# A change to a kernel

A Trainium2 kernel in Tile. Each change is traced through the code before it is run; then its result is given, and at the end why.

## The inputs

From the reference program:

~~~python
D_MODEL = 1024
BATCH = 1
SEQ = 1024
DEPTH = 2
DEC_BATCH = 8
DEC_SEQ = 1
PAST_LEN = 8192
PAGE_SIZE = 128
N_META = 16
N_MIXERS = 2
N_SSD_LAYERS = (DEPTH + 1) // 2
N_LRU_LAYERS = DEPTH // 2
CONV_WIDTH = 4
EPS = 1e-6
SSD_EXPAND = 2
D_INNER = SSD_EXPAND * D_MODEL
SSD_HEAD_DIM = 64
SSD_HEADS = D_INNER // SSD_HEAD_DIM
SSD_GROUPS = 8
SSD_HPG = SSD_HEADS // SSD_GROUPS
SSD_STATE = 128
SSD_CHUNK = 128
SSD_CONV_DIM = D_INNER + 2 * SSD_GROUPS * SSD_STATE
SSD_IN_DIM = D_INNER + SSD_CONV_DIM + SSD_HEADS
D_RNN = D_MODEL
LRU_BLOCKS = 8
LRU_BLOCK_W = D_RNN // LRU_BLOCKS
LRU_C = 8.0
D_FF = 4 * D_MODEL
kernel_name = "hybrid_ssd_rglru_decode_step"
~~~

The reference program's inputs, by name, type and shape:

~~~text
x_prompt: float32 [1, 1024, 1024]
x_sample: float32 [8, 1, 1024]
state_ssd_conv: float32 [1, 8, 3, 4096]
state_ssd_h: float32 [1, 8, 32, 64, 128]
state_lru_conv: float32 [1, 8, 3, 1024]
state_lru_h: float32 [1, 8, 1024]
meta_tokens: float32 [16, 1024]
norm_mix_pre: float32 [2, 1024]
norm_mix_post: float32 [2, 1024]
norm_ffn_pre: float32 [2, 1024]
norm_ffn_post: float32 [2, 1024]
ssd_w_in: float32 [1, 1024, 6176]
ssd_conv_w: float32 [1, 4, 4096]
ssd_conv_b: float32 [1, 4096]
ssd_dt_bias: float32 [1, 32]
ssd_a_log: float32 [1, 32]
ssd_d: float32 [1, 32]
ssd_norm: float32 [1, 2048]
ssd_w_out: float32 [1, 2048, 1024]
lru_w_in: float32 [1, 1024, 2048]
lru_b_in: float32 [1, 2048]
lru_conv_w: float32 [1, 4, 1024]
lru_conv_b: float32 [1, 1024]
lru_w_a: float32 [1, 8, 128, 128]
lru_b_a: float32 [1, 1024]
lru_w_x: float32 [1, 8, 128, 128]
lru_b_x: float32 [1, 1024]
lru_lambda: float32 [1, 1024]
lru_w_out: float32 [1, 1024, 1024]
lru_b_out: float32 [1, 1024]
ffn_w1: float32 [2, 1024, 4096]
ffn_w2: float32 [2, 4096, 1024]
~~~

## The kernel

This version passes the check below. Parts that the changes do not touch are left out, as marked.

~~~python
from contextlib import ExitStack
import numpy as np
import concourse.bass as bass
import concourse.tile as tile
from concourse import mybir
from concourse._compat import with_exitstack
from concourse.masks import make_identity
F32 = mybir.dt.float32
F16 = mybir.dt.float16
I32 = mybir.dt.int32
AF = mybir.ActivationFunctionType
OP = mybir.AluOpType
AX = mybir.AxisListType
PSUM = bass.MemoryType.PSUM
DRAM = bass.MemoryType.DRAM
RED = bass.bass_isa.ReduceOp
EXPSET = "natural_log_exp_and_others"
P = 128
# ... lines 19 to 23 left out
T = 1050
# ... lines 25 to 28 left out
G = 8
# ... lines 30 to 37 left out
SSMALL = [("cw", 128), ("cb", 32), ("dsk", 16), ("dtb", 32), ("alog", 32), ("hpair", 16), ("hpar", 128)]
# ... lines 39 to 49 left out
    def tile(self, shape, dt, name=None):
        n = 1
        for x in shape[1:]:
            n *= x
        for f in self.free:
            t, o = f
            if o + n <= t.shape[-1]:
                f[1] = o + n
                v = t[:shape[0], o:o + n]
                return v if len(shape) == 2 else v.rearrange("p (a b) -> p a b", a=shape[1])
        raise ValueError("no room")
# ... lines 61 to 88 left out
class Body:
# ... lines 90 to 102 left out
    def tab(self, *args, **kw):
        if self.last_tab is None or self.nc.scalar.hold:
            self.last_tab = self.nc.scalar.activation(*args, **kw)
        else:
            with self.tc.issue_after(self.last_tab.ins):
                self.last_tab = self.nc.scalar.activation(*args, **kw)
# ... lines 109 to 114 left out
    def setup(self):
        nc, tc, ctx = self.nc, self.tc, self.ctx
        self.const = ctx.enter_context(tc.tile_pool(name="const", bufs=1))
        self.tiny = ctx.enter_context(tc.tile_pool(name="tiny", bufs=3))
        self.upool = ctx.enter_context(tc.tile_pool(name="u", bufs=1))
        self.ws = ctx.enter_context(tc.tile_pool(name="ws", bufs=2))
        self.wh = ctx.enter_context(tc.tile_pool(name="wh", bufs=5))
        self.dram = ctx.enter_context(tc.tile_pool(name="dram", bufs=1, space=DRAM))
        self.psp = ctx.enter_context(tc.tile_pool(name="ps", bufs=1, space=PSUM))
        c = self.const
        self.table(EXPSET)
        self.ysctx = ExitStack()
        self.yspool = self.ysctx.enter_context(tc.tile_pool(name="yspool", bufs=1))
        self.v = {}
        for pool, parts, name in ((c, SMALL, "small"), (self.yspool, SSMALL, "ssmall")):
            off, n = offsets(parts)
            t = pool.tile([P, n], F32, name=name)
            nc.sync.dma_start(t, self.a[name])
            self.v.update({m: t[:, o:o + w] for m, (o, w) in off.items()})
        self.ident = c.tile([P, P], F32, name="ident")
        make_identity(tc.nc, self.ident)
        self.tri = self.yspool.tile([P, P], F32, name="tri")
        nc.gpsimd.memset(self.tri, 1.0)
        nc.gpsimd.affine_select(self.tri, self.tri, pattern=[[1, P]], compare_op=OP.is_ge, fill=0.0,
                                base=0, channel_multiplier=-1)
        self.ones = c.tile([P, P], F32, name="ones")
        nc.vector.memset(self.ones, 1.0)
        self.eps = c.tile([P, 1], F32, name="eps")
        nc.vector.memset(self.eps, EPS)
        gm = c.tile([P, 5], F32, name="gm")
        for i in range(4):
            nc.vector.tensor_reduce(gm[:, i:i + 1], self.v["gpre"][:, 8 * i:8 * i + 8], axis=AX.X, op=OP.max,
                                    apply_absolute_value=True)
        nc.vector.tensor_reduce(gm[:, 4:5], self.v["ng"], axis=AX.X, op=OP.max, apply_absolute_value=True)
        nc.vector.tensor_scalar(gm[:, 0:4], gm[:, 0:4], 32.04, None, op0=OP.mult)
        nc.vector.tensor_scalar(gm[:, 4:5], gm[:, 4:5], 16.01, None, op0=OP.mult)
        gb = c.tile([P, 5], F32, name="gb")
        nc.gpsimd.partition_all_reduce(gb, gm, P, RED.absmax)
        self.gbound = gb
        sg, pg = self.pow2(gb, 5, c, "g")
        self.ginv = c.tile([P, 5], F32, name="ginv")
        nc.vector.tensor_scalar(self.ginv, pg, 2.0 ** -14, None, op0=OP.mult)
        for i in (1, 3):
            nc.vector.tensor_scalar(self.ginv[:, i:i + 1], self.ginv[:, i:i + 1], 4.0, None, op0=OP.mult)
            nc.vector.tensor_scalar(sg[:, i:i + 1], sg[:, i:i + 1], 0.25, None, op0=OP.mult)
        self.gps = c.tile([P, 32], F32, name="gps")
        for i in range(4):
            nc.vector.tensor_scalar(self.gps[:, 8 * i:8 * i + 8], self.v["gpre"][:, 8 * i:8 * i + 8],
                                    sg[:, i:i + 1], None, op0=OP.mult)
        self.ngs = self.yspool.tile([P, 16], F32, name="ngs")
        nc.vector.tensor_scalar(self.ngs, self.v["ng"], sg[:, 4:5], None, op0=OP.mult)
        self.gmx = c.tile([P, 4], F32, name="gmx")
        self.ngate = 0
# ... lines 168 to 173 stand in the diff
        self.xT = [a["x01"][0], a["x01"][1], a["x2"]]
        sp = []
        x = lambda g: [(a["w_ssd_in"][3 * g + s], "a" if g + s else "d") for s in range(2)]
        z = lambda g: [(a["w_ssd_in"][3 * g + 2], "a")]
        sp += x(0) + [(a["w_dt"], "a", 32)]
        for g in range(G - 1):
            sp += x(g + 1) + z(g)
        sp += z(G - 1) + [(a["w_ssd_out"][s], "a") for s in range(8)]
        for l in range(2):
            for b in range(4):
                sp += [(a["w1"][l, 4 * b + s], "H" if b else "h") for s in range(4)]
                for s in range(4):
                    if (l, b) == (0, 2):
                        sp.append((a["w_lru_in"][4 + s], "g"))
                    sp.append((a["w2"][l, 4 * b + s], "S" if b < 3 else "2"))
            if l == 0:
                sp += [(a["w_lru_in"][s], "d") for s in range(4)] + [(a["w_lru_in"][4 + s], "s") for s in range(4)]
                sp += [(a["w_lru_out"][s], "d") for s in range(4)]
        self.specs = sp
        self.ready = []
        self.ahead = 2
        self.h1 = []
        self.nhid = 0
        self.wl = self.wlane()
        self.lanes.append(self.wl)
    def mm(self):
        t = self.mmtags[self.mmi % len(self.mmtags)]
        self.mmi += 1
        return self.psp.tile([P, 512], F32, tag=t, name="mm")
    def pow2(self, b, n, pool, tag):
        nc = self.nc
        q = pool.tile([P, n], F32, tag="q" + tag, name="q" + tag)
        nc.vector.tensor_scalar(q, b, 1e-25, 1e25, op0=OP.max, op1=OP.min)
        p = pool.tile([P, n], F32, tag="p" + tag, name="p" + tag)
        nc.vector.tensor_scalar(p.bitcast(I32), q.bitcast(I32), EXPMASK, None, op0=OP.bitwise_and)
        s = pool.tile([P, n], F32, tag="s" + tag, name="s" + tag)
        nc.vector.tensor_scalar(s.bitcast(I32), p.bitcast(I32), -1.0, POW2SUM, op0=OP.mult, op1=OP.add)
        return s, p
    def load_strip(self, src, cols=SW):
        st = self.ws.tile([P, KT * cols], F32, tag="ws", name="ws")
        self.nc.sync.dma_start(st, src)
        return st
    def strip_scale(self, gmax):
        nc, ty = self.nc, self.tiny
        gb = ty.tile([P, 1], F32, tag="wgb", name="wgb")
        nc.gpsimd.partition_all_reduce(gb, gmax, P, RED.absmax)
        s, p = self.pow2(gb, 1, ty, "w")
        inv = ty.tile([P, 1], F32, tag="winv", name="winv", bufs=8)
        nc.vector.tensor_scalar(inv, p, 2.0 ** -14, None, op0=OP.mult)
        return s, inv, gb
    def split(self, w, st, s, parts):
# ... lines 225 to 227 left out
        for i in range(parts):
            sl = slice(i * step, (i + 1) * step)
            nc.scalar.activation(w[:, 0, sl], st[:, sl], AF.Copy, scale=s[:, i:i + 1])
            yield
            h = step // 2
            for o in (i * step, i * step + h):
                nc.vector.scalar_tensor_tensor(w[:, 1, o:o + h], st[:, o:o + h], s[:, i:i + 1], w[:, 0, o:o + h],
                                               op0=OP.mult, op1=OP.subtract)
    def wconv(self, st, kind, cols=SW):
# ... lines 237 to 256 left out
        else:
# ... lines 258 to 260 left out
            for h in range(2):
                hs = slice(2 * h, 2 * h + 2)
                nc.vector.tensor_reduce(r4[:, hs], st.rearrange("p (k c) -> p k c", k=4)[:, hs], axis=AX.X, op=OP.max,
# ... lines 264 to 274 left out
        if kind in "2S":
# ... lines 276 to 292 left out
    def sums(self, wp, st, s, npair, parts):
# ... lines 294 to 297 left out
        for ks, sk in groups:
            for o, a in ((0, q(0, 0, ks)), (1, q(0, 1, ks)), (2, q(1, 1, ks))):
                hi, lo = wp[:, 0, o, ks], wp[:, 1, o, ks]
                nc.scalar.activation(hi, a, AF.Copy, scale=sk)
                nc.vector.scalar_tensor_tensor(lo, a, sk, hi, op0=OP.mult, op1=OP.subtract)
# ... lines 303 to 305 left out
        tt = nc.gpsimd.tensor_tensor
        for o, a, b, op in ((q(1, 1), q(1, 1), q(1, 0), OP.add), (q(1, 0), q(0, 0), q(1, 0), OP.subtract),
                            (q(0, 0), q(1, 1), q(0, 0), OP.subtract), (q(0, 1), q(0, 1), q(0, 0), OP.subtract)):
            tt(o, a, b, op=op)
# ... lines 310 to 312 left out
    def product(self, ps, i, w, B, T, npair):
        w, wp = w
        S = lambda i, j: lambda s, k: w[:, s, 2 * k + j, P * i:P * i + P]
        A = lambda o: lambda s, k: wp[:, s, o, k]
        lq = {1: A(0), 2: A(1), 3: S(0, 1), 4: A(2), 5: S(1, 1), 6: S(0, 0), 7: S(1, 0)}[i]
# ... lines 318 to 332 left out
    def wlane(self):
# ... lines 334 to 336 left out
        for i in range(len(self.specs)):
            cost = {"H": 2, "S": 2, "g": 0}.get(self.specs[i][1], 1)
# ... lines 339 to 342 left out
            yield from self.wconv(*staged.pop(i))
            yield
    def wneed(self):
        while not self.ready:
            next(self.wl)
        return self.ready.pop(0)
# ... lines 349 to 394 left out
    def rstd(self, sumsq, n, pool, w):
# ... lines 396 to 399 left out
        self.tab(r, ps[:, :w], AF.Ln, bias=self.eps, scale=1.0 / n)
        self.tab(r, r, AF.Exp, scale=-0.5)
# ... lines 402 to 410 left out
    def normed(self, x, ss, i, hi, lo, pool):
# ... lines 412 to 415 left out
        for h in range(2):
# ... lines 417 to 423 left out
            nc.vector.tensor_tensor(lo[:, ks], uf, hi[:, ks], op=OP.subtract)
            yield
    def boundary(self, m, ss, xc, piece, ipost, xdst, ipre, U, pool):
# ... lines 427 to 433 left out
        if ipre is None:
            dst = xdst.rearrange("p (k c) -> p k c", k=KT)[:, :, lo:hi]
            nv = KT if hi < WC[c] else 6
            for k in range(KT):
                if k >= nv:
                    nc.scalar.activation(m[:, k], m[:, k], AF.Copy, scale=gp[:, k:k + 1])
# ... lines 440 to 506 left out
        self.bndctx = ExitStack()
        self.bnd = self.bndctx.enter_context(self.tc.tile_pool(name="bnd", bufs=1, side="right", reuse_waits="tile"))
    def first_phase(self, strips, act, evac):
        for cc in ((0, 1), (2,)):
            for c in cc:
                while c not in self.udone:
                    self.tick()
            if cc == (2,):
                self.drain()
            for s, w in enumerate(strips):
                for m in range(2):
                    for c in cc:
                        ps = self.mm()
                        self.bundle(ps[:, :WC[c]], w[0], m, act, c)
                        evac(s, w, m, c, ps[:, :WC[c]])
                        self.tick()
        self.bndctx.close()
    def ssd(self):
        nc, tc = self.nc, self.tc
        a, v = self.a, self.v
        alltags = self.mmtags = ["mm0", "mm1", "mm2", "tp", "mm3", "cb", "yo", "st"]
        U = self.upool.tile([P, 2, KT, NV], F16, tag="u", name="U")
        self.uact = lambda k, c: (U[:, 0, k, cols(c)], U[:, 1, k, cols(c)])
        with tc.tile_pool(name="dts", bufs=1) as dts:
            with tc.tile_pool(name="rows", bufs=1, reuse_waits="tile") as rows, \
                    tc.tile_pool(name="tmp", bufs=1, reuse_waits="tile") as tmp:
                self.rows, self.tmp = rows, tmp
                self.conv = {}
                self.zt = {}
                px = self.start(U)
                dtt = Carve([rows.tile([P, 2, T], F32, tag="yf", name="dtt", bufs=2)
                             .rearrange("p t c -> p (t c)") for _ in range(2)])
                dtp = self.dt_phase(U, dts, dtt, self.wneed())
                next(dtp)
                next(dtp)
                next(dtp)
                for _ in px:
                    next(dtp, None)
                pe = self.fill(0)
                for i in range(6):
                    next(pe)
                    if i > 2:
                        next(dtp, None)
                nc.release()
                for _ in dtp:
                    pass
                self.silu_x(0)
                self.table(EXPSET)
                for g in range(G):
                    self.mmtags = ["mm0", "mm1", "mm2", "mm3"]
                    last = g == G - 1
# ... lines 558 to 564 stand in the diff
                        next(slots, None)
                        while pos < span * (si + 1) // nslot:
                            next(pe, None)
                            pos += 1
                    for _ in slots:
                        pass
                    if not last:
                        self.silu_x(g + 1)
                        for _ in pe:
                            pass
                        self.silu_z(g)
                        self.table(EXPSET)
                        self.lanes.append(self.group_norm(g))
                    else:
                        self.mmtags = alltags
                        self.silu_z(g)
                        self.table(EXPSET)
                        self.lanes.append(self.group_norm(g))
                        for _ in pe:
                            pass
                        self.drain()
        self.open_bnd()
        with tc.tile_pool(name="hb", bufs=1, reuse_waits="tile") as hb:
            self.half_b(hb)
        self.ysctx.close()
    def start_x(self, c):
        rows = self.rows
        room = None
        if c == 1:
            x = [rows.tile([P, E + 3], F32, tag="conv", name="xc", bufs=8)[:, :3 * CW] for _ in range(3)]
        else:
            nm, n = ("z", 1) if c else ("yf", 2)
            x = [rows.tile([P, 2, T], F32, tag=nm, name="xc", bufs=n).rearrange("p t c -> p (t c)")]
            if c:
                x.append(rows.tile([P, E + 3], F32, tag="pre", name="xc", bufs=2)[:, :2 * CW])
            else:
                t = rows.tile([P, 2, T], F32, tag=nm, name="xc", bufs=n).rearrange("p t c -> p (t c)")
                x.append(t[:, :2 * CW])
                room = t[:, 2 * CW:].rearrange("p (k c) -> p k c", c=CW)
        src = self.xT[c].rearrange("p (k c) -> p k c", k=KT)
        out = []
        for t in x:
            t = t.rearrange("p (k c) -> p k c", c=CW)
            n = min(t.shape[1], KT - len(out))
            h = (n + 1) // 2 if c == 0 else n
            for o in range(0, n, h):
                e = min(o + h, n)
                self.nc.sync.dma_start(t[:, o:e, :WC[c]], src[:, len(out) + o:len(out) + e])
            out += [t[:, k, :WC[c]] for k in range(n)]
        return out, room
    def start_norm(self, U, c, x, sq, ufs):
        nc, tmp = self.nc, self.tmp
# ... lines 617 to 619 left out
        ss = tmp.tile([P, 4, 128], F32, tag="L", name="ss", bufs=2).rearrange("p h d -> p (h d)")[:, :w]
# ... lines 621 to 627 left out
        r = self.rstd(ss, D, tmp, w)
        yield
        cs = cols(c)
# ... lines 631 to 635 left out
        for h in range(2):
            ks = slice(4 * h, 4 * h + 4)
            nc.scalar.activation(U[:, 0, ks, cs], ufs[h], AF.Copy)
        yield
        for h, eng in enumerate((nc.gpsimd if c == 0 else nc.vector, nc.vector)):
            ks = slice(4 * h, 4 * h + 4)
            eng.tensor_tensor(U[:, 1, ks, cs], ufs[h], U[:, 0, ks, cs], op=OP.subtract)
        yield
    def start(self, U):
        nc, rows, tmp, wl = self.nc, self.rows, self.tmp, self.wl
# ... lines 646 to 648 left out
        sq = [rows.tile([P, E + 3], F32, tag=t, name="sq", bufs=n) for t, n in (("conv", 8), ("pre", 2))]
        sq = [t[:, i * CW:(i + 1) * CW] for t in sq for i in range(3)]
        sq.append(tmp.tile([P, CW], F32, tag="gsq", name="sq", bufs=2))
        uf = tmp.tile([P, 2, 8, 128], F32, tag="h0", name="uf").rearrange("p t b n -> p (t b n)")[:, :4 * CW]
        ufs = [uf.rearrange("p (k c) -> p k c", k=4), room]
        nc.hold(True)
        n0 = self.start_norm(U, 0, x0, sq, ufs)
        next(n0)
        next(wl)
        n1, n2 = (self.start_norm(U, c, self.start_x(c)[0], sq, ufs) for c in (1, 2))
        for x in (n0, wl, n0, wl, n0, wl, n0, wl, wl, n1, wl, px, wl, px, n1, n2, px, n1, n1, n1, wl, px, wl, wl, wl,
                  px, n2, px, n2, n2, n2, wl, wl, px, wl, px, wl):
            next(x)
        nc.hold(False)
        return px
    def dt_phase(self, U, dts, dtt, w):
        nc, v = self.nc, self.v
        w, inv, _ = w
        inv = self.undo(inv, self.ginv[:, 0:1])
        ps = self.mm()
        for t in range(10):
            c0 = 24 + 128 * t if t < 8 else (8 if t == 8 else 0)
            i = 0
            for k in range(KT):
                for l, r in ((0, 0), (1, 0), (0, 1)):
                    nc.tensor.matmul(ps[:, 32 * t:32 * t + 32], U[:, l, k, c0:c0 + 128], w[:, r, k, :],
                                     start=i == 0, stop=i == 23)
                    i += 1
        N = 320
        x = dtt.tile([P, 10, 32], F32, name="dtx")
        nc.vector.scalar_tensor_tensor(x, ps[:, :N].rearrange("p (t h) -> p t h", h=32), inv,
                                       v["dtb"][:, None, :].to_broadcast([P, 10, 32]), op0=OP.mult, op1=OP.add)
        dt = dts.tile([P, 10, 32], F32, name="dt")
        f = lambda t: t.rearrange("p t h -> p (t h)")
        yield
        yield from self.softplus(f(dt), f(x), dtt, N, 2)
        nea = dtt.tile([P, 32], F32, name="nea")
        self.tab(nea, v["alog"], AF.Exp)
        av = dtt.tile([P, 10, 32], F32, name="av")
        nc.vector.scalar_tensor_tensor(av, dt, -1.0, nea[:, None, :].to_broadcast([P, 10, 32]), op0=OP.mult,
                                       op1=OP.mult)
        yield
        yield
        cps = self.mm()
        nc.tensor.matmul(cps[:, :288], self.tri, f(av)[:, :288], start=True, stop=True)
        cs = dts.tile([P, 9, 32], F32, name="cs")
        nc.vector.tensor_copy(f(cs), cps[:, :288])
        cps = self.mm()
        for i in range(3):
            nc.tensor.transpose(cps[:96, 128 * i:128 * i + 128], f(cs)[:, 96 * i:96 * i + 96], self.ident)
# ... lines 699 to 704 stand in the diff
        nc.tensor.matmul(tps[:, :256], self.ones, f(av)[:, :256], start=True, stop=True)
# ... lines 706 to 713 stand in the diff
        self.tab(f(dd), f(dd), AF.Exp)
        dtd = dts.tile([P, 9, 32], F32, name="dtd")
        nc.vector.tensor_tensor(f(dtd), f(dd), f(dt)[:, :288], op=OP.mult)
        yield
        dec = dtt.tile([8, 32], F32, name="dec")
        self.tab(dec, av[:8, 9, :], AF.Exp)
        yield
        fps = self.mm()
        fm = []
        for q, (src, nm) in enumerate(((dt[:8, 9], "dtfm"), (dec, "decfm"))):
            nc.tensor.transpose(fps[:32, 8 * q:8 * q + 8], src, self.ident[:8, :8])
            hb = dtt.tile([32, 16, 8], F32, name=f"hb{q}")
            nc.vector.tensor_tensor(hb, fps[:32, None, 8 * q:8 * q + 8].to_broadcast([32, 16, 8]),
                                    v["hpair"][:32, :, None].to_broadcast([32, 16, 8]), op=OP.mult)
            nc.tensor.matmul(fps[:, 128 + 128 * q:256 + 128 * q], v["hpar"][:32], f(hb), start=True, stop=True)
# ... lines 729 to 735 stand in the diff
        nc.scalar.activation(e, x, AF.Abs)
        self.tab(e, e, AF.Exp, scale=-1.0)
        w = n // parts
        ps = [tuple(t[:, i * w:(i + 1) * w] for t in (out, x, e, d, z)) for i in range(parts)]
        for _, _, e, d, z in ps:
            nc.vector.tensor_scalar(d, e, 2.0, None, op0=OP.add)
        for _, _, e, d, z in ps:
            nc.vector.reciprocal(d, d)
        for _, _, e, d, z in ps:
            nc.vector.tensor_tensor(e, e, d, op=OP.mult)
        for _, _, e, d, z in ps:
            nc.vector.tensor_tensor(z, e, e, op=OP.mult)
        yield
        for _, _, e, d, z in ps:
            nc.vector.tensor_scalar(d, z, 2.0 / 17, None, op0=OP.mult)
        for c in (15, 13, 11, 9, 7, 5, 3, 1):
            for _, _, e, d, z in ps:
                nc.vector.scalar_tensor_tensor(d, d, 2.0 / c, z if c > 1 else e, op0=OP.add, op1=OP.mult)
        for o, x, e, d, z in ps:
            nc.vector.scalar_tensor_tensor(o, x, 0.0, d, op0=OP.max, op1=OP.add)
    def evac_ext(self, pre, ps, c, inv, bias=0.0):
        nc = self.nc
        if c == 0:
            dst = pre[:, 0:32].rearrange("p (b s) -> p b s", s=4)[:, :, 3]
            nc.scalar.activation(dst, ps[:, 0:8], AF.Identity, scale=inv, bias=bias)
            nc.scalar.activation(pre[:, 35:35 + 342], ps[:, 8:350], AF.Identity, scale=inv, bias=bias)
        else:
            n = WC[c]
            o = c * CW + 27
            nc.scalar.activation(pre[:, o:o + n], ps[:, :n], AF.Identity, scale=inv, bias=bias)
    def conv_tile(self, pre, out, w4, b1, cvo):
        nc = self.nc
        nc.scalar.activation(out, pre[:, 3:3 + E], AF.Identity, scale=w4[:, 3:4], bias=b1)
        for k in range(3):
            nc.vector.scalar_tensor_tensor(out, pre[:, k:k + E], w4[:, k:k + 1], out, op0=OP.mult, op1=OP.add)
        nc.gpsimd.tensor_copy(cvo[:, 0:3], pre[:, 1072:1075])
        nc.gpsimd.tensor_copy(cvo[:, 3:27].rearrange("p (b s) -> p b s", s=3),
                              pre[:, 0:32].rearrange("p (b s) -> p b s", s=4)[:, :, 1:4])
    def new_pre(self, state, tag="pre", bufs=2):
        nc = self.nc
        pre = self.rows.tile([P, E + 3], F32, tag=tag, name="pre", bufs=bufs)
        nc.gpsimd.tensor_copy(pre[:, 0:32].rearrange("p (b s) -> p b s", s=4)[:, :, 0:3],
                              state.rearrange("p (b s) -> p b s", s=3))
        nc.gpsimd.memset(pre[:, 32:35], 0.0)
        return pre
    def proj_x(self, g, start=False):
        nc, v = self.nc, self.v
        if start:
            st = self.yspool.tile([P, 4 * T], F16, tag="ysp", name="cst0").bitcast(F32)[:, :96]
            st = st.rearrange("p (j s) -> p j s", j=4)
        else:
            st = self.tmp.tile([P, 4, 24], F32, tag="cst", name="cst", bufs=2)
        nc.sync.dma_start(st, self.a["ssd_cst"][g])
        cvo = self.tmp.tile([P, 4, 27], F32, tag="cvo", name="cvo", bufs=2)
        rows = []
        def tile(j, pre):
            out = self.rows.tile([P, E + 3], F32, tag="conv", name="conv", bufs=8)[:, :E]
            rows.append(out)
            ti = 4 * g + j
            self.conv_tile(pre, out, v["cw"][:, 4 * ti:4 * ti + 4], v["cb"][:, ti:ti + 1], cvo[:, j])
            if j == 3:
                nc.gpsimd.dma_start(self.a["ssd_conv_o"][g], cvo)
        def strip():
            w, inv, _ = self.wneed()
# ... lines 800 to 821 left out
                    pre = self.new_pre(st[:, j])
                    for c in range(3):
                        ps = self.mm()
                        self.bundle(ps[:, :WC[c]], w, m, self.uact, c)
                        self.evac_ext(pre, ps, c, inv)
                        if c == 2:
                            tile(j, pre)
                        self.tick()
                        yield
        self.conv[g] = rows
    def silu_x(self, g):
        for r in self.conv[g]:
            self.tab(r, r, AF.Silu)
    def silu_z(self, g):
        z = self.zt[g][:, :, :NV]
        self.tab(z, z, AF.Silu)
    def proj_z(self, g):
        nc = self.nc
        z = self.rows.tile([P, 2, T], F32, tag="z", name="z", bufs=1)
        self.zt[g] = z
        w, inv, _ = self.wneed()
        inv = self.undo(inv, self.ginv[:, 0:1])
        for m in range(2):
            for c in range(3):
                ps = self.mm()
                self.bundle(ps[:, :WC[c]], w, m, self.uact, c)
                nc.scalar.activation(z[:, m, cols(c)], ps[:, :WC[c]], AF.Copy, scale=inv)
                self.tick()
                yield
    def fill(self, g):
        if g + 1 < G:
            yield from self.proj_x(g + 1)
            yield from self.proj_z(g)
        else:
            yield from self.proj_z(g)
            yield from self.half_a()
    def ssd_group(self, g):
        nc, v, psp, tmp = self.nc, self.v, self.psp, self.tmp
        x0, x1, Bf, Cf = self.conv.pop(g)
        xs = (x0, x1)
        yf = self.rows.tile([P, 2, T], F32, tag="yf", name="yf", bufs=2)
        self.yfs[g] = yf
        hs = slice(4 * g, 4 * g + 4)
        ident, tri = self.ident, self.tri
        S = {}
        hst = [None]
        h0 = tmp.tile([P, 2, 8, 128], F32, tag="h0", name="h0")
        nc.sync.dma_start(h0, self.a["ssd_h0"][g])
        fl = lambda t: t.rearrange("p h d -> p (h d)")
        def dims(i):
# ... lines 872 to 883 stand in the diff
            L = tmp.tile([P, 4, 128], F32, tag="L", name="L", bufs=2)
# ... lines 885 to 908 stand in the diff
            xdt, xdd, L, Bt = S.pop(i)
            st = psp.tile([P, 512], F32, tag="st", name="st")
# ... lines 911 to 947 stand in the diff
                nc.tensor.transpose(tp[:8, 128 * q:128 * q + 128], src[:, 0:32:4], ident)
            row = tmp.tile([8, 2, 128], F32, tag="yt", name="row", bufs=2)
            nc.scalar.activation(row.rearrange("p q n -> p (q n)"), tp[:8, :256], AF.Copy)
            d = self.bcd[g % 2]
            nc.sync.dma_start(d, row)
            bc = self.wh.tile([P, 2, KT * SW], F16, tag="wh", name="bc").rearrange("p s c -> p (s c)").bitcast(F32)
            bc = bc[:, :2048].rearrange("p (b q n) -> p b q n", b=8, q=2)
            nc.sync.dma_start(bc, d[None].to_broadcast([P, 8, 2, 128]))
            S["bc"] = bc
        def sample_a():
            hv = h0.rearrange("p t b n -> p (t b) n")
            dv = self.decfm[:, 2 * g:2 * g + 2].rearrange("p t b -> p (t b)")
            nc.gpsimd.tensor_tensor(hv, hv, dv[:, :, None].to_broadcast([P, 16, 128]), op=OP.mult)
            xd = tmp.tile([P, 2, 8], F32, tag="xds", name="xds")
            for t in range(2):
                nc.vector.tensor_tensor(xd[:, t], xs[t][:, 0:32:4], self.dtfm[:, 2 * g + t], op=OP.mult)
            S["xd"] = xd
            S["ys"] = tmp.tile([P, 2, 8], F32, tag="ys", name="ys")
        def sample_b(b2):
            xd, ys, bc = S["xd"], S["ys"], S["bc"]
            for b in (2 * b2, 2 * b2 + 1):
                Bb, Cb = bc[:, b, 0], bc[:, b, 1]
                for t in range(2):
                    nc.vector.scalar_tensor_tensor(h0[:, t, b], Bb, xd[:, t, b:b + 1], h0[:, t, b], op0=OP.mult, op1=OP.add)
                for t in range(2):
                    nc.vector.scalar_tensor_tensor(Bb, h0[:, t, b], 1.0, Cb, op0=OP.mult, op1=OP.mult,
                                                   accum_out=ys[:, t, b:b + 1])
            if b2 == 3:
                nc.gpsimd.dma_start(self.a["ssd_h_s"][g], h0)
        def sample_c():
            for t in range(2):
                nc.vector.scalar_tensor_tensor(yf[:, t, 0:8], xs[t][:, 0:32:4],
                                               v["dsk"][:, 2 * g + t:2 * g + t + 1], S["ys"][:, t],
# ... lines 981 to 1002 stand in the diff
            if i in (3, 4, 5, 6):
                sample_b(i - 3)
            if i == 8:
                sample_c()
            yield
        nc.gpsimd.dma_start(self.a["ssd_h_p"][g], hst[0])
    def group_norm(self, g):
        nc, tmp = self.nc, self.tmp
        z = self.zt.pop(g)
        yf = self.yfs.pop(g)
        ysp = self.yspool.tile([P, 2, 2, NV], F16, tag="ysp", name="ysp", bufs=1)
        self.ysp = ysp
        sqs = []
        for c in range(3):
            cs = cols(c)
            nc.vector.tensor_tensor(yf[:, :, cs], yf[:, :, cs], z[:, :, cs], op=OP.mult)
            sq = [tmp.tile([P, CW], F32, tag="gsq", name="gsq", bufs=2)[:, :WC[c]] for _ in range(2)]
            for t in range(2):
                nc.scalar.activation(sq[t], yf[:, t, cs], AF.Square)
            nc.gpsimd.tensor_tensor(sq[0], sq[0], sq[1], op=OP.add)
            yield
            yield
            yield
            r = self.rstd(sq[0], 256, tmp, WC[c])
            for t in range(2):
                nc.vector.scalar_tensor_tensor(yf[:, t, cs], yf[:, t, cs], self.ngs[:, 2 * g + t:2 * g + t + 1], r,
                                               op0=OP.mult, op1=OP.mult)
            nc.scalar.activation(ysp[:, :, 0, cs], yf[:, :, cs], AF.Copy)
            nc.vector.tensor_tensor(ysp[:, :, 1, cs], yf[:, :, cs], ysp[:, :, 0, cs], op=OP.subtract)
        if g < G - 1:
            nc.gpsimd.dma_start(self.yd[g], ysp.rearrange("p t s c -> p (t s c)"))
    def half_a(self):
        nc = self.nc
        yA = self.upool.tile([P, 4, 2, 2, NV], F16, tag="u", name="yA")
        for g in range(4):
            nc.sync.dma_start(yA[:, g].rearrange("p t s c -> p (t s c)"), self.yd[g])
        act = lambda k, c: (yA[:, k // 2, k % 2, 0, cols(c)], yA[:, k // 2, k % 2, 1, cols(c)])
        for s in range(4):
            w, inv, _ = self.wneed()
            inv = self.undo(inv, self.ginv[:, 4:5])
            for m in range(2):
                for c in range(3):
                    ps = self.mm()
                    self.bundle(ps[:, :WC[c]], w, m, act, c)
                    ev = self.tmp.tile([P, 4, 128], F32, tag="L", name="ev", bufs=2)
                    ev = ev.rearrange("p h d -> p (h d)")[:, :WC[c]]
                    nc.scalar.activation(ev, ps[:, :WC[c]], AF.Copy, scale=inv)
                    mm = 2 * s + m
                    nc.gpsimd.dma_start(self.mad[c][:, mm * WC[c]:(mm + 1) * WC[c]], ev)
                    self.tick()
                    yield
    def half_b(self, hb):
# ... lines 1055 to 1065 left out
        for s in range(4):
            w, inv, _ = self.wneed()
# ... lines 1068 to 1073 left out
    def ffn(self, l):
# ... lines 1075 to 1082 left out
        for b in range(4):
            H = fp.tile([P, 3, KT, 2, CW], F16, tag="H", name="H")
            rs = {}
            def square(c, s, r):
# ... lines 1087 to 1092 left out
                for j, o, e in parts:
                    nc.vector.tensor_tensor(Hv[:, 1, j, o:e], h[:, j, o:e], Hv[:, 0, j, o:e], op=OP.subtract)
# ... lines 1095 to 1098 left out
            def evac(s, w, m, c, ps):
# ... lines 1100 to 1103 left out
                nc.scalar.activation(r[:, m * n:m * n + n], ps, AF.Relu, scale=w[2])
                if m:
                    square(c, s, rs.pop((s, c))[:, :2 * n])
            if b == 0:
                self.first_phase([self.wneed() for _ in range(3)], act, evac)
# ... lines 1109 to 1120 left out
            else:
                while tl in self.lanes:
                    self.tick()
                for s in range(4):
                    w, _, ti = self.wneed()
                    for c in range(3):
                        z = self.unit(w, self.parts(U, TT, c), c, 4, fp)
                        nc.scalar.activation(z, z, AF.Relu, scale=ti)
                        square(c, s, z)
                        self.tick()
            if b < 3:
                for s in range(4):
                    w, inv, _ = self.wneed()
                    for c in range(3):
# ... lines 1135 to 1137 left out
                        if b == 0:
                            nc.scalar.activation(o, z, AF.Copy, scale=inv)
# ... lines 1140 to 1144 left out
            else:
# ... lines 1146 to 1151 left out
                ws = [self.wneed()[:2] for _ in range(4)]
# ... lines 1153 to 1159 left out
    def t_sums(self, f, t1, t234):
        nc = self.nc
        b12, b11, b22, b21 = (f[:, i] for i in range(4))
        for o, a, op in ((b22, b12, OP.subtract), (b12, b11, OP.subtract), (b11, b22, OP.add), (b21, b11, OP.subtract)):
            nc.gpsimd.tensor_tensor(o, o, a, op=op)
        yield
        for src, hi, lo in ((f[:, 0], t1[:, 0], t1[:, 1]), (f[:, 1:4], t234[:, :, 0], t234[:, :, 1])):
            nc.scalar.activation(hi, src, AF.Copy)
            nc.vector.tensor_tensor(lo, src, hi, op=OP.subtract)
# ... lines 1169 to 1183 left out
    def unit(self, w, BT, c, npair, fp):
        nc = self.nc
        n = WC[c] // 2
        B, T = BT
        pa, pb, pc, pd = (self.mm()[:, :2 * n].rearrange("p (l n) -> p l n", l=2) for _ in range(4))
# ... lines 1189 to 1193 left out
        for i in (1, 6, 5, 7, 3, 4, 2):
# ... lines 1195 to 1198 left out
            if i == 7:
                nc.vector.tensor_tensor(xy, pb, zv[:, 2:3].to_broadcast([P, 2, n]), op=OP.add)
# ... lines 1201 to 1210 left out
    def lru(self):
# ... lines 1212 to 1222 left out
        for _ in self.softplus(spn, ngl, sm, 8):
# ... lines 1224 to 1242 left out
        def strip():
            w, inv, _ = self.wneed()
            return w, self.undo(inv, self.ginv[:, 2:3])
        self.first_phase([strip() for _ in range(3)], act, xr_evac)
# ... lines 1247 to 1249 left out
        def pair_lane():
            gw = E // 4
            for p2 in range(4):
# ... lines 1253 to 1256 left out
                for j in js:
                    wab = lq.tile([P, 2, 128], F32, tag="wab", name="wab", bufs=2)
                    nc.sync.dma_start(wab, a["w_ab"][:, j])
                    for i, (nm, b1) in enumerate((("rr", "lba"), ("ri", "lbx"))):
                        o = lq.tile([P, E], F32, tag=nm, name=nm, bufs=2)
                        for q in range(4):
                            es = slice(q * gw, (q + 1) * gw)
                            ps = self.mm()
                            nc.tensor.matmul(ps[:, :gw], wab[:, i], xr[j][:, es], start=True, stop=True)
                            self.tab(o[:, es], ps[:, :gw], AF.Sigmoid, bias=v[b1][:, j:j + 1])
                        rs[j, i] = o
                    yield
                for j in js:
                    th = lq.tile([P, E], F32, tag="rt", name="rt", bufs=2)
                    rs[j, 2] = th
                    self.tab(th, rs[j, 0], AF.Tanh, scale=a8[:, j:j + 1])
                for j in js:
                    self.tab(rs[j, 0], rs[j, 0], AF.Exp, scale=n8[:, j:j + 1])
# ... lines 1275 to 1281 left out
                for j in js:
                    self.tab(rs[j, 2], rs[j, 2], AF.Sqrt)
                yield
                for j in js:
# ... lines 1286 to 1289 left out
                    hs = h[:, 0:32:4]
                    nc.vector.tensor_tensor(hs, av[:, 0:32:4], v["lh0"][:, 8 * j:8 * j + 8], op=OP.mult)
                    nc.vector.tensor_tensor(hs, hs, bt[:, 0:32:4], op=OP.add)
                    nc.gpsimd.tensor_copy(lc[:, j, 0:1], h[:, E - 1:E])
                    nc.gpsimd.tensor_copy(lc[:, j, 1:9], hs)
# ... lines 1295 to 1316 left out
        sy, py = self.pow2(yb, 1, sm, "y")
        yinv = one("yinv")
        nc.vector.tensor_scalar(yinv, py, 2.0 ** -14, None, op0=OP.mult)
        def y_lane(p2):
# ... lines 1321 to 1323 left out
            for j in js:
                gt = Y[:, j].bitcast(F32).rearrange("p s c -> p (s c)")
                self.tab(gt, gt, AF.Gelu_apprx_tanh)
            yield
            for j in js:
# ... lines 1329 to 1334 left out
                nc.vector.tensor_tensor(Y[:, j, 1], y, Y[:, j, 0], op=OP.subtract)
                yield
        for s in range(4):
            w = strip()
            for m in range(2):
                j = 2 * s + m
                gt = Y[:, j].bitcast(F32).rearrange("p s c -> p (s c)")
                for c in range(3):
                    ps = self.mm()
                    self.bundle(ps[:, :WC[c]], w[0], m, act, c)
                    nc.scalar.activation(gt[:, cols(c)], ps[:, :WC[c]], AF.Identity, scale=w[1],
                                         bias=v["lbin"][:, 8 + j:9 + j])
# ... lines 1347 to 1355 left out
        def evac2(piece, mm, ps, inv, o):
            nc.scalar.activation(o, ps, AF.Identity, scale=inv, bias=v["lbout"][:, mm:mm + 1])
        ws = []
        for s in range(4):
            w, inv, _ = self.wneed()
# ... lines 1361 to 1377 left out
def _layout(i):
# ... lines 1379 to 1413 left out
    parts = dict(gpre=np.concatenate([_fm(x) for x in pre], 1), gpost=np.concatenate([_fm(x) for x in post], 1),
                 ng=_fm(i["ssd_norm"][0]), cw=_fm(i["ssd_conv_w"][0][:, cidx]), cb=_fm(i["ssd_conv_b"][0][cidx]),
# ... lines 1416 to 1426 left out
def _unlayout(r):
# ... lines 1428 to 1441 left out
    hs = r["ssd_h_s"].reshape(G, P, 2, 8, P).transpose(3, 0, 2, 1, 4).reshape(1, 8, 32, 64, P)
    lh = r["lru_h_o"].transpose(2, 1, 0).reshape(9, D)
    out = (y_p, y_s, sp[None, None], hp, lp[None, None], lh[None, 0:1], ss[None], hs, ls[None], lh[None, 1:9])
# ... lines 1445 to 1459 left out
~~~

## The check

Each version is built for the chip and then run in the instruction-level simulator with its race detector on. The run must end, and the outputs must be finite and agree with the reference within bounds. A version can fail by a data race, a semaphore race, a deadlock, NaN or inf, wrong values, a read of memory that it has not written, or a refusal by the build. The simulator fills memory that was never written with NaN and refuses most reads of bytes that still belong to an earlier tile. Tile gives a tile its slot at its first write; tiles of one tag take their slots in the order in which the code first writes them, while other ready work may be reordered; a deadlock over slots is found when the kernel is built.

## Change 1, to the kernel above

~~~diff
--- before.py
+++ after.py
@@ -168,6 +168,7 @@
         self.xd = [[self.dram.tile([P, KT * w], F32, name=f"xd{i}{c}") for c, w in enumerate(WC)] for i in range(3)]
         self.yd = [self.dram.tile([P, 4 * NV], F16, name=f"yd{i}") for i in range(G)]
         self.csd = self.dram.tile([288, P], F32, name="csd")
+        self.esd = self.dram.tile([288, P], F32, name="esd")
         self.bcd = [self.dram.tile([8, 2, P], F32, name=f"bcd{i}") for i in range(2)]
         self.mad = [self.dram.tile([P, KT * w], F32, name=f"mad{c}") for c, w in enumerate(WC)]
         a = self.a
@@ -558,7 +559,7 @@
                     if g:
                         pe = self.fill(g)
                     slots = self.ssd_group(g)
-                    nslot = 13
+                    nslot = 12
                     span = 15 if g else 10
                     pos = 0
                     for si in range(nslot):
@@ -699,6 +700,9 @@
         csr = dtt.tile([96, 3, 128], F32, name="csr")
         nc.scalar.activation(csr, cps[:96, :384].rearrange("p (i c) -> p i c", i=3), AF.Copy)
         nc.sync.dma_start(self.csd.rearrange("(i p) c -> p i c", i=3), csr)
+        esr = dtt.tile([96, 3, 128], F32, name="esr")
+        self.tab(esr, csr, AF.Exp)
+        nc.sync.dma_start(self.esd.rearrange("(i p) c -> p i c", i=3), esr)
         ncs = dts.tile([P, 9, 32], F32, name="ncs")
         nc.vector.tensor_scalar(f(ncs), f(cs), -1.0, None, op0=OP.mult)
         tps = self.mm()
@@ -706,8 +710,6 @@
         nc.tensor.matmul(tps[:, 256:288], self.ones[:16, :], f(av)[:16, 256:288], start=True, stop=True)
         ecd = dts.tile([P, 8, 32], F32, name="ecd")
         self.tab(f(ecd), tps[:, :256], AF.Exp)
-        es = dts.tile([P, 9, 32], F32, name="es")
-        self.tab(f(es), f(cs), AF.Exp)
         dd = dtt.tile([P, 9, 32], F32, name="dd")
         nc.vector.tensor_tensor(f(dd), f(ncs), tps[:, :288], op=OP.add)
         nc.vector.tensor_scalar(f(dd), f(dd), 0.0, None, op0=OP.min)
@@ -729,7 +731,7 @@
             fm.append(dts.tile([P, 16, 8], F32, name=nm))
             nc.vector.tensor_copy(f(fm[q]), fps[:, 128 + 128 * q:256 + 128 * q])
         self.dtfm, self.decfm = fm
-        self.dt, self.cs, self.ncs, self.ecd, self.es, self.dtd = dt, cs, ncs, ecd, es, dtd
+        self.dt, self.ncs, self.ecd, self.dtd = dt, ncs, ecd, dtd
     def softplus(self, out, x, pool, n, parts=1):
         nc = self.nc
         e, d, z = (pool.tile([P, n], F32, name=m) for m in ("spe", "spd", "spz"))
@@ -872,12 +874,12 @@
             if i == 0:
                 return 16, 8, slice(32, 48), 8
             return 128, i - 1, slice(48 + 128 * (i - 1), 176 + 128 * (i - 1)), 24 + 128 * (i - 1)
-        def pe_a(i, cb):
+        def pe_a(i):
             Q, tt, es, _ = dims(i)
-            tp = psp.tile([P, 512], F32, tag="tp", name="tp")
+            tp = psp.tile([P, 512], F32, tag=("tp", "cb")[i % 2], name="tp")
             for t, src in enumerate((x0, x1, Bf)):
                 nc.tensor.transpose(tp[:Q, 128 * t:128 * t + 128], src[:, es], ident)
-            nc.tensor.matmul(cb[:Q, :Q], Bf[:, es], Cf[:, es], start=True, stop=True)
+            nc.tensor.matmul(tp[:Q, 384:384 + Q], Bf[:, es], Cf[:, es], start=True, stop=True)
             return tp
         def spread(i):
             Q, tt, es, _ = dims(i)
@@ -885,24 +887,27 @@
             r = 32 * tt + 4 * g
             nc.sync.dma_start(L[:Q, :, :Q], self.csd[None, r:r + 4, :Q].to_broadcast([Q, 4, Q]))
             S["L", i] = L
-        def ew_a(i, tp, cb):
+            if i:
+                ex = tmp.tile([P, 2, 128], F32, tag="yt", name="ex", bufs=2)
+                for h in range(2):
+                    nc.sync.dma_start(ex[64 * h:64 * h + 64], self.esd[None, r + h:r + 4:2].to_broadcast([64, 2, 128]))
+                S["ex", i] = ex
+        def ew_a(i, tp):
             Q, tt, es, _ = dims(i)
             xdt = tmp.tile([P, 4, 64], F32, tag="xdt", name="xdt", bufs=2)
             xdd = tmp.tile([P, 4, 64], F32, tag="xdd", name="xdd", bufs=2)
             L = S.pop(("L", i))
             for h in range(4):
-                nc.vector.tensor_scalar(L[:Q, h, :Q], L[:Q, h, :Q], self.ncs[:Q, tt, 4 * g + h:4 * g + h + 1], 0.0,
-                                        op0=OP.add, op1=OP.min)
-            self.tab(L[:Q, :, :Q], L[:Q, :, :Q], AF.Exp)
+                self.tab(L[:Q, h, :Q], L[:Q, h, :Q], AF.Exp, bias=self.ncs[:Q, tt, 4 * g + h:4 * g + h + 1])
             tv = tp[:Q, :256].rearrange("p (h d) -> p h d", h=4)
             nc.vector.tensor_tensor(xdt[:Q], tv, self.dt[:Q, tt, hs, None].to_broadcast([Q, 4, 64]), op=OP.mult)
             nc.vector.tensor_tensor(xdd[:Q], tv, self.dtd[:Q, tt, hs, None].to_broadcast([Q, 4, 64]), op=OP.mult)
             Bt = tmp.tile([P, 128], F32, tag="Bt", name="Bt", bufs=2)
             nc.scalar.activation(Bt[:Q], tp[:Q, 256:384], AF.Copy)
             cbm = tmp.tile([P, 128], F32, tag="cbm", name="cbm", bufs=2)
-            nc.vector.tensor_tensor(cbm[:Q, :Q], cb[:Q, :Q], tri[:Q, :Q], op=OP.mult)
-            nc.vector.tensor_tensor(L[:Q, :, :Q], L[:Q, :, :Q], cbm[:Q, None, :Q].to_broadcast([Q, 4, Q]),
-                                    op=OP.mult)
+            nc.vector.tensor_tensor(cbm[:Q, :Q], tp[:Q, 384:384 + Q], tri[:Q, :Q], op=OP.mult)
+            nc.vector.scalar_tensor_tensor(L[:Q, :, :Q], L[:Q, :, :Q], 1.0, cbm[:Q, None, :Q].to_broadcast([Q, 4, Q]),
+                                           op0=OP.min, op1=OP.mult)
             S[i] = xdt, xdd, L, Bt
         def pe_b(i):
             Q, tt, es, _ = dims(i)
@@ -911,37 +916,29 @@
             nc.tensor.matmul(st[:, :256], Bt[:Q], fl(xdd[:Q]), start=True, stop=True)
             yo = psp.tile([P, 512], F32, tag="yo", name="yo")
             if i:
-                nc.tensor.matmul(yo[:, :256], Cf[:, es], fl(hst[0]), start=True, stop=True)
+                for t in range(2):
+                    nc.tensor.matmul(yo[:, 128 * t:128 * t + 128], fl(hst[0][:, 2 * t:2 * t + 2]), Cf[:, es], start=True,
+                                     stop=True)
             for h in range(4):
-                nc.tensor.matmul(yo[:Q, 256 + 64 * h:320 + 64 * h], L[:Q, h, :Q], xdt[:Q, h], start=True, stop=True)
+                p, o = 64 * (h % 2), 256 + 128 * (h // 2)
+                nc.tensor.matmul(yo[p:p + 64, o:o + Q], xdt[:Q, h], L[:Q, h, :Q], start=True, stop=True)
             return st, yo
         def ew_b(i, st, yo):
-            Q, tt, es, _ = dims(i)
+            Q, tt, es, c0 = dims(i)
             hn = tmp.tile([P, 4, 64], F32, tag="hst", name="hst", bufs=2)
-            yt = tmp.tile([P, 256], F32, tag="yt", name="yt", bufs=2)
             if i == 0:
                 nc.vector.tensor_copy(fl(hn), st[:, :256])
-                nc.vector.tensor_copy(yt[:Q], yo[:Q, 256:])
             else:
                 nc.gpsimd.tensor_tensor(hn, hst[0], self.ecd[:, tt, hs, None].to_broadcast([P, 4, 64]), op=OP.mult)
                 nc.vector.tensor_tensor(fl(hn), fl(hn), st[:, :256], op=OP.add)
-                nc.vector.tensor_tensor(yt.rearrange("p (h d) -> p h d", h=4),
-                                        yo[:, :256].rearrange("p (h d) -> p h d", h=4),
-                                        self.es[:, tt, hs, None].to_broadcast([P, 4, 64]), op=OP.mult)
-                nc.vector.tensor_tensor(yt, yt, yo[:, 256:], op=OP.add)
-            hst[0] = hn
-            S["y", i] = yt
-        def pe_c(i, cb):
-            Q = dims(i)[0]
-            yt = S.pop(("y", i))
-            for t in range(2):
-                nc.tensor.transpose(cb[:, 128 + 128 * t:128 + 128 * t + Q], yt[:Q, 128 * t:128 * t + 128],
-                                    ident[:Q, :Q])
-        def ew_c(i, cb):
-            Q, tt, es, c0 = dims(i)
             for t in range(2):
                 nc.vector.scalar_tensor_tensor(yf[:, t, c0:c0 + Q], xs[t][:, es], v["dsk"][:, 2 * g + t:2 * g + t + 1],
-                                               cb[:, 128 + 128 * t:128 + 128 * t + Q], op0=OP.mult, op1=OP.add)
+                                               yo[:, 256 + 128 * t:256 + 128 * t + Q], op0=OP.mult, op1=OP.add)
+            if i:
+                ex = S.pop(("ex", i))
+                nc.vector.tensor_tensor(fl(ex), yo[:, :256], fl(ex), op=OP.mult)
+                nc.gpsimd.tensor_tensor(yf[:, :, c0:c0 + Q], yf[:, :, c0:c0 + Q], ex, op=OP.add)
+            hst[0] = hn
         def sample_bc():
             tp = self.mm()
             for q, src in enumerate((Bf, Cf)):
@@ -981,22 +978,17 @@
                                                op0=OP.mult, op1=OP.add)
         n = 9
         spread(0)
-        for i in range(n + 2):
+        for i in range(n + 1):
             if i + 1 < n:
                 spread(i + 1)
-            cb = psp.tile([P, 512], F32, tag="cb", name="cb")
-            if 0 <= i - 2 < n:
-                pe_c(i - 2, cb)
-            if 0 <= i - 1 < n:
+            if i:
                 rb = pe_b(i - 1)
             if i < n:
-                ra = pe_a(i, cb)
-            if 0 <= i - 2 < n:
-                ew_c(i - 2, cb)
-            if 0 <= i - 1 < n:
+                ra = pe_a(i)
+            if i:
                 ew_b(i - 1, *rb)
             if i < n:
-                ew_a(i, ra, cb)
+                ew_a(i, ra)
             if i == 1:
                 sample_bc()
                 sample_a()
~~~

### Trace

1. Hunks in order.
- Setup: new DRAM tile `esd` [288, 128].
- `ssd`: `nslot` 13 to 12.
- `dt_phase`: `esr` = Exp(`csr`), carved from `dtt`, stored to `esd`; `es` removed from `dts`; `self.cs`, `self.es` dropped.
- `pe_a`: `tp` alternates tags "tp" and "cb"; the B·C matmul goes to `tp` columns 384 onward.
- `spread`: for i > 0 a tile `ex`, tag "yt", bufs=2, loaded by two sync DMAs from `esd`.
- `ew_a`: the add and min before Exp are replaced by a biased Exp per head, with min 1.0 afterwards.
- `pe_b`: operands swapped, `yo` becomes feature-major.
- `ew_b`: writes `yf` directly and consumes `ex`; `yt`, `pe_c`, `ew_c` removed.
- Loop: `n + 1` trips.

2. Room for `esr`. `dtt` is two rows of 2·1050 = 2100 floats, first fit. Order: `dtx` 320, `spe`/`spd`/`spz` 960 (1280), `nea` 32 (1312), `av` 320 (1632), `csr` 384 (2016). `esr` 384 would reach 2400, so it goes to row 2 (384). `dd` 288 goes to row 2 (672), `dec` 32 to row 1 (2048), `hb0`, `hb1` 128 each to row 2 (928). Everything fits. `esr` is fully written by the Exp before the DMA reads it, and `esd` is written in `dt_phase`, which `for _ in dtp: pass` exhausts before the first `ssd_group`.

3. Rows of `esd`. Row index is 32·tt + head. `r + h:r + 4:2` gives rows r, r+2 for partitions 0–63 and r+1, r+3 for 64–127, so `ex[64h.., t]` is head 2t+h. The matmul with `fl(hst[0][:, 2t:2t+2])` puts head 2t on partitions 0–63 and 2t+1 on 64–127 of column block t. These match. Largest row with i > 0: tt = 7, g = 7, r + 3 = 255 < 288.

4. PSUM. `tp` holds three transposes in columns 0–383 and the matmul in 384–511: one bank, each written with a start and never accumulated. `yo` holds 0–255 from the state matmuls and 256 + 128·(h//2) at partitions 64·(h%2); this agrees with `yo[:, 256 + 128 * t ...]` read against `xs[t]`. At i = 0 only Q = 16 columns are written and only those are read; `if i:` guards `yo[:, :256]`. The GpSimd add takes `yf` and `ex`, both SBUF. Each VectorE instruction has one PSUM input. Tags stay at eight banks.

5. Slots of tag "yt", bufs=2. Users after the change: `ex` in `spread` and `row` in `sample_bc` (`tag="yt", name="row", bufs=2`). `ex(k)` is first written in `spread(k)` at trip k−1 and last read in `ew_b(k)` at trip k+1.
- Before the loop: `spread(0)` makes no `ex`.
- Trip 0: `spread(1)` writes `ex1`, slot A.
- Trip 1: `spread(2)` writes `ex2`, slot B. `ew_b(0)` pops no `ex`. Then `sample_bc()` writes `row`, a third tile, which needs A or B.
- Trip 2: `spread(3)` writes `ex3`; `ew_b(1)` reads `ex1` and frees A.
So `row` and `ex3` are written in the code before the release they need. Whether that is fatal depends on a dependency cycle.

6. Does the release of `ex1` depend on `row` or `ex3`? `ew_b(1)` needs `yo` and `st` from `pe_b(1)`, which needs `ew_a(1)` (trip 1, `L1` from `spread(1)`) and `hst[0]` from `ew_b(0)`. None involves `row`, `bc` or `ex3`. Ready work may be reordered, so `ew_b(1)` runs, A frees and `row` takes it. The Copy into `row` needs only the transposes in an `mm` bank; the DMA to `bcd` reads it and frees A. `ex3` takes A. `ex2` frees at `ew_b(2)`, which needs `L2`; tag "L" has its own two slots, and `L2` waits only for `pe_b(0)`. From there `ex(k+2)` waits on `ew_b(k)`, which needs `L(k)`, not `ex(k+2)`. Last: `ex8` at trip 7, read at trip 9. One side effect: the held `mm` bank and `self.tab` chain. The `row` Copy is a plain activation outside the chain, and the other three `mm` tags continue. `bc` needs a "wh" slot as before. No data cycle appears in the printed lines; the weight lane's use of "wh" is left out.

7. Yields. The loop now yields 10 times; `sample_b` at trips 3–6 and `sample_c` at trip 8 still run. `nslot` was 13 for 11 yields and is 12 for 10; `next(slots, None)` and `for _ in slots` absorb the surplus.

8. Range of the new Exp. `L[s, h, t]` holds cs[t], broadcast from `csd`; the bias is `ncs[s]` = −cs[s]. The argument is cs[t] − cs[s]. `av` = −dt·exp(alog) ≤ 0, so cs decreases along the chunk. For t ≥ s the argument is ≤ 0. For t < s it is positive: the sum of dt·exp(alog) over up to 127 positions. The old line `op0=OP.add, op1=OP.min` with 0.0 clamped this before Exp; now nothing does. fp32 exp overflows past about 88.7, that is a mean dt·exp(alog) above 0.70 over a full chunk. The input draw is not printed. With softplus dt and exp(alog) of several units for some of the 32 heads over 64 chunk-groups, such a sum is likely to exceed 88.7, and the clamp on `dd` and the new min suggest the author expected it. Then `L` holds +inf in SBUF after the activation.

9. Does the inf survive? The next instruction computes min(L, 1.0)·cbm. min(inf, 1.0) = 1.0, and `cbm` = cb·`tri` is 0 for t < s, so the entry becomes 0, not inf·0. For t ≥ s, min(exp(x), 1) equals exp(min(x, 0)). The order op0 = min, op1 = mult closes the NaN path, and the outputs equal the old ones. The inf exists only between the Exp and that instruction. The check demands finite outputs; whether the simulator stops on an intermediate inf, the Trainium skill does not say. `esr` = exp(cs) has arguments ≤ 0 and cannot overflow.

10. Removed work. `pe_c`/`ew_c` carried the `yf` write; now VectorE writes `yf[:, t, c0:c0+Q]` and GpSimd adds `ex` on the same tile, a read-after-write that Tile tracks. Dropping the `cb` tile per trip leaves "cb" used on odd i, with `tp(i)` read by `ew_a(i)` in the same trip. `sample_c` writes columns 0:8, disjoint from c0 ≥ 8.

11. Weighing. Space, indices, banks and first writes close. Two risks remain: the transient +inf in `L`, closed for the outputs by `op0=OP.min, op1=OP.mult` but a failure if flagged on the way; and three "yt" tiles on two slots, closed by `ew_b(1)` being independent of `row` and `ex3`. The riskiest new access is the write of `row` at trip 1, which relies on reordering. On the printed lines the forecast is a pass, with NaN/inf next and a slot deadlock after it.

Verdict before the run: it passes the check (chance of passing: 57 in 100).

### Result

The version produced NaN or inf.

~~~text
NonfiniteError: dt.float32@L_1260_set+256:[[512, 128], [1, 128]]_acted has 933 nonfinite elements, 5.694580078125%
~~~

## Trying a fix

Steps 8 and 9 found it: the unclamped biased Exp in `ew_a` overflows for t < s. `L_1260_set+256` is head 2's 128 by 128 block of `L`, and 933 of its 16384 elements are 5.69 percent. The later min comes too late; the argument needs a bound before Exp.

~~~diff
--- before.py
+++ after.py
@@ -732,5 +732,5 @@
             nc.vector.tensor_copy(f(fm[q]), fps[:, 128 + 128 * q:256 + 128 * q])
         self.dtfm, self.decfm = fm
-        self.dt, self.ncs, self.ecd, self.dtd = dt, ncs, ecd, dtd
+        self.dt, self.cs, self.ncs, self.ecd, self.dtd = dt, cs, ncs, ecd, dtd
     def softplus(self, out, x, pool, n, parts=1):
         nc = self.nc
@@ -898,4 +898,6 @@
             xdd = tmp.tile([P, 4, 64], F32, tag="xdd", name="xdd", bufs=2)
             L = S.pop(("L", i))
+            nc.vector.tensor_tensor(L[:Q, :, :Q], L[:Q, :, :Q], self.cs[:Q, tt, hs, None].to_broadcast([Q, 4, Q]),
+                                    op=OP.min)
             for h in range(4):
                 self.tab(L[:Q, h, :Q], L[:Q, h, :Q], AF.Exp, bias=self.ncs[:Q, tt, 4 * g + h:4 * g + h + 1])
~~~

One minimum against cs[s] makes the Exp argument min(cs[t], cs[s]) - cs[s], never above zero, so every element is finite and kept entries with t >= s are unchanged. `cs` already sits in `dts`, which stays open, so no space is added. The remaining risk is a fault that the early stop hid: the feature-major `yo`, the `ex` rows, or a race in the new order. The trace's index checks hold, so a pass is likelier. Chance of passing: 85 in 100.

The patched version passed the check.

The pass confirms that bounding the Exp argument removes the non-finite `L`, and the check found no second fault behind it; the patched version was not run on a chip. It cures the fault, since the program no longer makes the inf. It takes back part of the removed work: one VectorE minimum per chunk and group returns before the Exp, and `self.cs` is kept. The later min with 1.0 stays, likely redundant. No other printed Exp needs the same mend.

## Why change 1 failed

The deciding rule comes from the message: the simulator stops at a non-finite activation result, before `op0=OP.min, op1=OP.mult` can mask it. In the kernel before the change, `op0=OP.add, op1=OP.min` with 0.0 capped the argument ahead of the Exp.

By the code's arithmetic, min(inf, 1.0)·0 = 0, so likely only the checker objects; not run on a chip.

The trace in hindsight. Step 8 found the overflow, and its figures hold (88.7/127 ≈ 0.70). Step 9 stopped short: it showed that the outputs stay finite and left open whether an intermediate inf ends the run. Step 11 then counted the risk as "closed for the outputs", though it added "a failure if flagged on the way", and it wrongly called the write of `row` the riskiest new access and forecast a pass.

The check lists "NaN or inf" as a failure apart from wrong values. With step 8 already stating "Then `L` holds +inf in SBUF after the activation", a fault that depends on no schedule, the ranking should have put it first. The removed clamp and the surviving `OP.min` on `dd` before its Exp pointed the same way.

The second suspicion, three "yt" tiles on two slots, was rightly closed: the failing version built and ran, and the patched version leaves those lines unchanged and passes.

To carry over. When a change moves a clamp from before an Exp to after it, keep the Exp's argument below the overflow point for every element written, including those a mask later zeroes; this simulator rejects a non-finite activation result even if the next instruction would remove it.
